# A change to a kernel

A Trainium2 kernel in raw Bass. Each change is traced through the code before it is run; then its result is given, and at the end why.

## The inputs

From the reference program:

~~~python
D_MODEL = 1024
BATCH = 1
SEQ = 256
DEPTH = 1
DEC_BATCH = 8
DEC_SEQ = 4
PAST_LEN = 2048
PAGE_SIZE = 128
ML_H = 4
ML_DK = 128
ML_DV = 128
ML_W = ML_H * ML_DV
MLSTM_CHUNK = 64
GD_H = 4
GD_DK = 128
GD_DV = 128
GD_W = GD_H * GD_DV
GD_CONV_CH = 2 * GD_H * GD_DK + GD_W
CONV_W = 4
GDN_CHUNK = 64
XA_H = 4
XA_DH = 128
XA_W = XA_H * XA_DH
MEM_LEN = 256
N_GROUPS = 4
EXPERTS_PER_GROUP = 4
N_EXPERTS = N_GROUPS * EXPERTS_PER_GROUP
TOP_K_IN_GROUP = 2
D_EXPERT = 512
EPS = 1e-6
IN_SIZES = (ML_H * ML_DK, ML_H * ML_DK, ML_W, ML_H, ML_H, ML_W,
            GD_CONV_CH, GD_H, GD_H, GD_W,
            XA_W,
            D_MODEL, D_MODEL, D_MODEL)
N_IN = sum(IN_SIZES)
kernel_name = 'hybrid_mlstm_gdn_memxattn_hmoe_step'
~~~

The reference program's inputs, by name, type and shape:

~~~text
x_prompt: float32 [1, 256, 1024]
x_sample: float32 [8, 4, 1024]
mem_prompt: float32 [1, 256, 1024]
cache_mem_k: float32 [1, 8, 256, 4, 128]
cache_mem_v: float32 [1, 8, 256, 4, 128]
state_mlstm_C: float32 [1, 8, 4, 128, 128]
state_mlstm_n: float32 [1, 8, 4, 128]
state_mlstm_m: float32 [1, 8, 4]
state_gdn_S: float32 [1, 8, 4, 128, 128]
state_gdn_conv: float32 [1, 8, 3, 1536]
norm_mix: float32 [1, 1024]
w_in: float32 [1, 1024, 7696]
b_igate: float32 [1, 4]
b_fgate: float32 [1, 4]
mlstm_norm: float32 [1, 512]
conv_w: float32 [1, 4, 1536]
a_log: float32 [1, 4]
dt_bias: float32 [1, 4]
gdn_norm: float32 [1, 128]
mem_norm: float32 [1, 1024]
w_mem_kv: float32 [1, 1024, 1024]
w_br_mlstm: float32 [1, 512, 1024]
w_br_gdn: float32 [1, 512, 1024]
w_br_xattn: float32 [1, 512, 1024]
w_out: float32 [1, 1024, 1024]
norm_ffn: float32 [1, 1024]
w_router_group: float32 [1, 1024, 4]
b_router_group: float32 [1, 4]
w_router_expert: float32 [1, 1024, 16]
b_router_expert: float32 [1, 16]
w_exp_gate: float32 [1, 16, 1024, 512]
w_exp_up: float32 [1, 16, 1024, 512]
w_exp_down: float32 [1, 16, 512, 1024]
final_norm: float32 [1024]
~~~

## The kernel

This version passes the check below. Parts that the changes do not touch are left out, as marked.

~~~python
from contextlib import ExitStack
import numpy as np
import concourse.bass as bass
from concourse import mybir
F32 = mybir.dt.float32
I32 = mybir.dt.int32
ALU = mybir.AluOpType
ACT = mybir.ActivationFunctionType
AX = mybir.AxisListType
D = 1024
KD = D // 128
SEQ, NB, DS = 256, 8, 4
NS = NB * DS
T = SEQ + NS
TILES = [(0, 128), (128, 128), (SEQ, NS)]
# ... lines 16 to 25 left out
G, EG = 4, 4
E = G * EG
SLOTS = 64
EPS = 1e-6
NEG = -1e30
RING, UNIT = 6, 4096
# ... lines 32 to 35 left out
PASSES = -(-T // SLOTS)
# ... lines 37 to 45 left out
C_ID, C_NEGP, C_NEGS, C_LVL = 0, 128, 256, 288
C_SEL = C_LVL + LEVELS * 128
C_BROW = C_SEL + H * 128
C_BCOL = C_BROW + NB * NS
C_IOTA = C_BCOL + NB
C_TRI = C_IOTA + SLOTS
C_FIRST = C_TRI + 128
C_N = C_FIRST + 3 * EG
C_RST = C_N
# ... lines 55 to 61 stand in the diff
    t[:, C_ID:C_ID + 128] = s == l
    t[:, C_NEGP:C_NEGP + 128] = np.where((s // L == l // L) & (s <= l), 0, NEG)
    t[:NS, C_NEGS:C_NEGS + NS] = np.where((s // DS == l // DS) & (s <= l), 0, NEG)[:NS, :NS]
# ... lines 65 to 78 left out
def bc(ap, *shape):
    return ap.to_broadcast(list(shape))
def build(nc, a, out):
    ctx = ExitStack()
    def sb(name, *shape):
        return ctx.enter_context(nc.sbuf_tensor(name, list(shape), F32))
    def sem(name):
        return ctx.enter_context(nc.semaphore(name))
    ring = sb("ring", 128, RING, UNIT)
    cst = sb("cst", 128, C_N)
# ... lines 89 to 94 left out
    PS = ctx.enter_context(nc.psum_tensor("PS", [128, 8, 512], F32))
    ident = cst[:, C_ID:C_ID + 128]
# ... lines 97 to 107 left out
    def place(start, *shape):
        n = int(np.prod(shape[1:]))
        assert start + n <= ARENA, (start, shape)
        v = arena[0:shape[0], start:start + n]
        if len(shape) == 3:
            v = v.rearrange("p (a b) -> p a b", b=shape[2])
        if len(shape) == 4:
            v = v.rearrange("p (a b c) -> p a b c", b=shape[2], c=shape[3])
        return v, start + n
# ... lines 117 to 133 left out
    rst = tiny(128, 3)
    negmax = tiny(128, H)
    psumx = tiny(128, H)
    COL_RS, COL_W, COL_IW, COL_EN, COL_G, COL_B, COL_EG, COL_KD = range(8)
    full = [sem(f"full{b}") for b in range(8)]
    free = [sem(f"free{b}") for b in range(8)]
# ... lines 140 to 150 left out
    def dstep(ins):
        steps["dve"] += 1
        ins.then_inc(dve_step, 1)
        nc.vector.wait_ge(dve_step, steps["dve"])
# ... lines 155 to 158 left out
    S = {}
    def sg(name):
        if name not in S:
            S[name] = sem(name)
        return S[name]
# ... lines 164 to 189 left out
    B0 = p
# ... lines 191 to 195 left out
    M0 = p
# ... lines 197 to 263 left out
    kds = cst[0:NS, C_SEL:C_SEL + W]
    vns = cst[0:NS, C_LVL + 256:C_LVL + 256 + W]
# ... lines 266 to 268 left out
    Ss[3], q = spare(q, 128, NB, DH)
    vnb[1], q = spare(q, NS, NB, DH)
# ... lines 271 to 277 stand in the diff
    assert p <= PAIR_STEP
    x2T = hT[:, :, :]
    hg, p = place(M0, 128, KD, 4 * SLOTS)
    assert PAIR_STEP + UNIT <= M0 and p <= ARENA - 3 * D
# ... lines 282 to 288 stand in the diff
    actb = brT[0][:, :, :].rearrange("p a b -> p (a b)")[:, 512:1024].rearrange("p (a b) -> p a b", a=2)
    actT = [brT[0][:, :, :].rearrange("p a b -> p (a b)")[:, 256 * j:256 * j + 256] for j in range(2)]
    actT += [cst[:, C_LVL + 256 * j:C_LVL + 256 * j + 256] for j in range(2)]
    OUT_ORDER = ((0, 0), (0, 1), (2, 0), (2, 1), (1, 0), (1, 1))
    LAST_ORDER = (2, 0, 1)
# ... lines 294 to 305 stand in the diff
    rtmp = tiny(128, 3, 4)
    rt1 = tiny(128, 12, 3)
    msk = tiny(128, 3, E)
    not_in = tiny(128, 3, EG)[:, :, 0:2 * FIRST_PAIRS]
    first_rank = tiny(128, 3, EG)[:, :, 0:2 * FIRST_PAIRS]
    rkm = tiny(128, 3, E)
    le4 = tiny(128, 3, E)
# ... lines 313 to 339 left out
    for kind, j, n in (("br", 0, 0), ("gate", 0, 0), ("gate", 0, 1), ("gate", 2, 0), ("br", 2, 0), ("gate", 2, 1),
                       ("gate", 1, 0), ("gate", 1, 1), ("br", 1, 0)):
# ... lines 342 to 354 left out
    def unit(name):
        return ring[:, unit_no[name] % RING0, :]
    GROUP = [("xT", j, (5, 6, 7, 5)[j]) for j in range(4)] + [("gu", e, e % 2) for e in range(4)]
    GROUP += [("aT", e, 2) for e in range(4)] + [("dn", j, 3 + j % 2) for j in range(4)]
    g_uses, g_count = {}, [0] * 8
# ... lines 360 to 368 stand in the diff
                   for s_ in range(8)]
    def pair_no(kind, e, g):
        return 6 * g + G_PAIRS.index(("gu", e) if kind in "gu" else ("d", e // 2))
    def gslot(kind, e, g):
        return PAIR_SLOTS[pair_no(kind, e, g) % NPAIR] + ((kind == "u") if kind in "gu" else e % 2)
    def gunits(s_):
        if s_ < RING:
            return ring[:, s_:s_ + 2, :]
        return arena[:, 0:2 * PAIR_STEP].rearrange("p (a b) -> p a b", a=2)[:, :, 0:UNIT]
    def gunit(kind, e, g):
        s_ = gslot(kind, e, g)
        return ring[:, s_, :] if s_ < RING else arena[:, (s_ - RING) * PAIR_STEP:(s_ - RING) * PAIR_STEP + UNIT]
    def pair_rows(rows, pr_, g):
        r = SLOTS * (EG * g + 2 * pr_)
        return rows[r:r + 2 * SLOTS, :]
    def z_written(pr_, p, g):
        return sg(f"z_out{pr_}"), Z_SIGNALS[pr_] * p + 16 * g
    def gready(kind, e, p, g):
        s_ = gslot(kind, e, g)
        before = slot_before[s_] // RING0 + 1
# ... lines 389 to 395 stand in the diff
    def gtaken(kind, j, p, g):
        b, n = g_order(kind, j, p, g)
        return free[b], n
    def moved(kind, j, p, g):
        b, n = g_order(kind, j, p, g)
        return free[b], n + 1
    def gbank(kind, j):
        return PS[:, g_uses[(kind, j)][0], :]
    def gfull(kind, j):
        return full[g_uses[(kind, j)][0]]
    def gfree(kind, j):
        return free[g_uses[(kind, j)][0]]
# ... lines 408 to 413 left out
    def _(pe):
        def use(name, b):
            uses[name] = (b, count[b])
            if count[b]:
                pe.wait_ge(free[b], count[b])
# ... lines 419 to 434 left out
        pe.transpose(o[:, 0:NV], vrow, ident[0:NV, 0:NV]).then_inc(full[6], 1)
        pe.wait_ge(sg("xin4"), 16)
        turn_rows(4, (2, 3))
        def samples(o, src, chunks, w, done):
# ... lines 439 to 442 left out
            ins.then_inc(done, 1)
# ... lines 444 to 456 left out
        pe.wait_ge(*taken(("xT", 4, 1)))
# ... lines 458 to 485 left out
        pe.wait_ge(*taken(("xT", 2, 1)))
# ... lines 487 to 544 left out
        for t, (t0, n) in enumerate(TILES):
# ... lines 546 to 617 left out
        pe.transpose(o[0:NB * H + H, 0:128], nst, ident).then_inc(full[3], 1)
# ... lines 619 to 645 left out
        for t, (t0, n) in enumerate(TILES):
# ... lines 647 to 710 left out
        pe.transpose(o[:, 0:128], hcs, ident).then_inc(full[7], 1)
# ... lines 712 to 763 left out
        for t, (t0, n) in enumerate(TILES):
# ... lines 765 to 894 left out
        def turn_mixed(t, hf):
# ... lines 896 to 898 left out
            if t == 2:
                pe.transpose(o[:, 0:128], mixs[:, hf, :], ident).then_inc(full[hf], 1)
# ... lines 901 to 906 left out
        for nn in range(2):
# ... lines 908 to 934 left out
        def keep_busy(n):
            pe.wait_ge(free[3], count[3])
# ... lines 937 to 959 left out
        pe.wait_ge(sg("msk"), 1)
        pe.wait_ge(sg("ones"), 1)
        o = use("rank", 2)
        for t, (t0, n) in enumerate(TILES):
# ... lines 964 to 967 left out
        for u, (t0, n) in enumerate(TILES):
# ... lines 969 to 973 left out
        def pick_rows(pr_):
            pe.wait_ge(sg("h2p"), 3)
            pe.wait_ge(sg("pick"), pr_ + 1)
            for hf in range(2):
                pe.wait_ge(*gtaken("xT", 2 * pr_ + hf, 0, 0))
# ... lines 979 to 984 left out
                ins.then_inc(gfull("xT", 2 * pr_ + hf), 1)
        def turn_slots(pr_, p, g):
# ... lines 987 to 989 left out
            pe.wait_ge(*((sg(f"xg{pr_}"), 16 * (3 * p + g)) if g else
                         (sg(f"xf{pr_}"), 16 * (p + (pr_ >= FIRST_PAIRS)))))
            for hf in range(2):
                pe.wait_ge(*gtaken("xT", 2 * pr_ + hf, p, g))
                o = gbank("xT", 2 * pr_ + hf)
                for c in range(4):
                    ins = pe.transpose(o[:, 128 * c:128 * c + 128],
                                       xg[pr_][:, 512 * hf + 128 * c:512 * hf + 128 * c + 128], ident)
                ins.then_inc(gfull("xT", 2 * pr_ + hf), 1)
        def group(p, g):
            if g == 0:
                turn_slots(0, p, 0)
            for e in range(EG):
# ... lines 1003 to 1008 stand in the diff
                    turn_act(0, p, g)
                    turn_act(1, p, g)
                if e == 3 and g < G - 1:
                    turn_slots(1, p, g + 1)
# ... lines 1013 to 1019 stand in the diff
            pe.wait_ge(*gtaken("gu", e, p, g))
            o = gbank("gu", e)
            w = gunits(gslot("g", e, g))
            for k in range(KD):
                if e % 2 == 0 and k % 4 == 0:
                    pe.wait_ge(*moved("xT", e + k // 4, p, g))
# ... lines 1026 to 1030 left out
        def turn_act(e, p, g):
            pe.wait_ge(sg("act"), (4 * p + g) * 4 + (e + 1))
            pe.wait_ge(*gtaken("aT", e, p, g))
            o = gbank("aT", e)
# ... lines 1035 to 1044 stand in the diff
                    for x in range(2):
                        pe.wait_ge(*gready("d", 2 * pr_ + x, p, g))
                pe.wait_ge(*gtaken("dn", 2 * pr_ + nn, p, g))
                o = gbank("dn", 2 * pr_ + nn)
                for c in range(4):
                    hf, cc = c // 2, c % 2
                    for x in range(2):
                        w = gunit("d", 2 * pr_ + x, g)[:, D * c + 512 * nn:D * c + 512 * nn + 512]
                        ins = pe.matmul(o[64 * x:64 * x + 64, :],
                                        actT[2 * pr_ + x][:, 128 * cc + 64 * hf:128 * cc + 64 * hf + 64], w,
                                        start=(c == 0), stop=(c == 3))
                ins.then_inc(gfull("dn", 2 * pr_ + nn), 1)
# ... lines 1057 to 1065 left out
    def _(sp):
# ... lines 1067 to 1069 left out
        sp.dma_start(ident, a["table"][:, C_ID:C_ID + 128]).then_inc(sg("id_in"), 16)
        for j in (3, 4):
            sp.dma_start(xin[:, j, :], a["mem_prompt"][0, 128 * (j - 3):128 * (j - 2), :]).then_inc(sg(f"xin{j}"), 16)
        r = 0
        for x, n in ((a["norm_mix"][0], KD), (a["mem_norm"][0], KD), (a["mlstm_norm"][0], H),
                     (a["gdn_norm"][0], 1), (a["norm_ffn"][0], KD)):
            sp.dma_start(vrow[r:r + n, :], x.rearrange("(r c) -> r c", c=128)).then_inc(sg("vrow_in"), 16)
# ... lines 1077 to 1082 left out
        for j, (t0, n) in enumerate(TILES):
            x = a["x_prompt"][0, t0:t0 + n, :] if j < 2 else a["x_sample"].rearrange("b s d -> (b s) d")
            sp.dma_start(xin[0:n, j, :], x).then_inc(sg(f"xin{j}"), 16)
        load_unit(1, *units[1])
        sp.dma_start(cst[:, C_NEGP:C_N], a["table"][:, C_NEGP:C_N]).then_inc(sg("cst_in"), 16)
# ... lines 1088 to 1092 left out
        def last_reader(q, p):
            g, j = divmod(q, 6)
            kind, e = G_PAIRS[j]
            return gfilled("gu", e, p, g) if kind == "gu" else gfilled("dn", 2 * e + 1, p, g)
        def load_pair(q, p):
            first = isinstance(p, int)
            g, j = divmod(q, 6)
            kind, e = G_PAIRS[j]
# ... lines 1101 to 1106 stand in the diff
                sp.wait_ge(sg("Ss_out"), 16 * H)
            elif s_ == 6:
                sp.wait_ge(*filled(("hbT", 2)))
                sp.wait_ge(sg("kv_out"), 32)
            else:
                for x in (s_, s_ + 1):
                    sp.wait_ge(*filled(unit_last[units[slot_before[x]][0]]))
            for kd_, ex in ((("g", e), ("u", e)) if kind == "gu" else (("d", 2 * e), ("d", 2 * e + 1))):
# ... lines 1115 to 1120 left out
                if q == 6 * G - 1:
                    sp.dma_start(dst[:, :, 0:512], src[:, :, 0:512]).then_inc(sg("d_half"), 16)
                else:
                    sp.dma_start(dst, src).then_inc(ring_full[gslot(kd_, ex, g)], 16)
            if q == NPAIR - 1:
                sp.wait_ge(sg("x_out"), 96 * (p + 1))
                for pr_ in range(FIRST_PAIRS if first else 0, 2):
                    sp.dma_start(xg[pr_], pair_rows(xrows, pr_, 0)).then_inc(sg(f"xf{pr_}"), 16)
            if q == 6 * G - 1:
                for ex in (2, 3):
                    src = a["w_exp_down"][0, EG * g + ex].rearrange("(c p) n -> p c n", p=128)
                    dst = gunit("d", ex, g).rearrange("p (c n) -> p c n", c=4)
                    sp.dma_start(dst[:, :, 512:1024], src[:, :, 512:1024]) \
                        .then_inc(ring_full[gslot("d", ex, g)], 16)
# ... lines 1135 to 1144 stand in the diff
            if n >= RING0:
                sp.wait_ge(*filled(unit_last[units[n - RING0][0]]))
            load_unit(n, name, src)
            if unit_no["gout"] <= n < unit_no["gout"] + 2:
                r = 512 * (n - unit_no["gout"])
                sp.dma_start(xrows[r:r + 512, :].rearrange("(p c) n -> p c n", p=128), bc(zrow, 128, 4, D)) \
                    .then_inc(sg("zeroed"), 16)
        load_pairs(0)
        sp.wait_ge(sg("flag"), 1)
# ... lines 1154 to 1166 stand in the diff
        small_in = sg("small_in")
        for dst, src in ((bias4[:, 0:1], a["b_igate"][0]), (bias4[:, 1:2], a["b_fgate"][0]),
                         (bias4[:, 2:3], a["dt_bias"][0]), (bias4[:, 3:4], a["a_log"][0])):
            pool.dma_start(dst, src.rearrange("(n a) -> n a", a=1)).then_inc(small_in, 16)
        pool.dma_start(brb[:, 0:G], a["b_router_group"][0].partition_broadcast(128)).then_inc(small_in, 16)
        pool.dma_start(brb[:, G:20], a["b_router_expert"][0].partition_broadcast(128)).then_inc(small_in, 16)
        pool.dma_start(rset, a["table"][0:H, C_RST:C_RST + T]).then_inc(small_in, 16)
# ... lines 1174 to 1241 left out
        for t, (t0, n) in enumerate(TILES):
            x = a["x_prompt"][0, t0:t0 + n, :] if t < 2 else a["x_sample"].rearrange("b s d -> (b s) d")
            pool.dma_start(x2[0:n, t, :], x).then_inc(sg("x2_in"), 16)
# ... lines 1245 to 1247 left out
        pool.dma_start(gfin, a["final_norm"].partition_broadcast(128)).then_inc(sg("gfin_in"), 16)
        ticks = [0]
        def waited(p):
            if not isinstance(p, int):
                pool.wait_ge(sg("tick"), POOL_TICKS * (p - 1) + (ticks[0] + 1))
                pool.tensor_tensor(tick, ident[0:1, 0:1], ident[0:1, 0:1], ALU.mult).then_inc(sg("tick"), 1)
                ticks[0] += 1
        def scatter_rows():
            for t, (t0, n) in enumerate(TILES):
                for k in range(2):
# ... lines 1258 to 1271 stand in the diff
        def slots_group(p, g):
            if g == 0:
                pool.wait_ge(sg("x_out"), 96 * (p + 1))
                for pr_ in range(2):
                    pool.wait_ge(*gfilled("xT", 2 * pr_ + 1, p, 0))
                    read_slots(pr_, p, 1)
            for pr_ in range(2):
# ... lines 1279 to 1296 stand in the diff
        pool.wait_ge(sg("sid"), 1)
        scatter_rows()
        for g in range(G):
            slots_group(0, g)
        pool.wait_ge(sg("flag"), 1)
# ... lines 1302 to 1315 stand in the diff
    @block.scalar
    def _(act):
        def run(o, i, f, **kw):
            return act.activation(o, i, f, **kw)
        act.preload_act_table_set("natural_log_exp_and_others")
# ... lines 1321 to 1330 left out
        def copy_out(name, o, i, scale=1.0, wait=True):
            if wait:
                act.wait_ge(*filled(name))
            run(o, i, ACT.Copy, scale=scale).then_inc(freed(name), 1)
        def rows_out(name, t, o, scale, f=ACT.Copy, done=None):
# ... lines 1336 to 1338 left out
            else:
                for c in range(4):
                    ins = run(o[0:NS, t, 128 * c:128 * c + 128], bank_of((name, t))[NS * c:NS * c + NS, 0:128], f,
                              scale=scale)
            ins.then_inc(done or freed((name, t)), 1)
        for name, o in (("kvK", memk), ("kvV", memv)):
            for m in range(2):
                act.wait_ge(*filled((name, m)))
                act.mul(o[:, m, :], bank_of((name, m)), rstd[:, 3 + m:4 + m]).then_inc(freed((name, m)), 1)
# ... lines 1348 to 1352 left out
        run(ROW_B, bank_of("gates")[96:100, 0:T], ACT.Exp, scale=-1.0).then_inc(sg("rowB"), 1)
        act.wait_ge(sg("rowZ"), 1)
        astep(run(ROW_E, ROW_E, ACT.Exp))
        run(ROW_E, ROW_E, ACT.Ln, bias=1.0).then_inc(sg("rowL"), 1)
        for t, (t0, n) in enumerate(TILES):
            rows_out("q", t, q_t, 1.0)
        for t, (t0, n) in enumerate(TILES):
            rows_out("k", t, k_t, QSCALE)
        act.wait_ge(sg("rowX"), 1)
        run(STK_EN, ROW_M, ACT.Exp, scale=-1.0)
# ... lines 1363 to 1365 left out
        run(STK_KD, ROW_KD, ACT.Exp).then_inc(sg("rows"), 1)
        act.preload_act_table_set("exp_and_others")
        for t, (t0, n) in enumerate(TILES):
# ... lines 1369 to 1378 left out
        for t, (t0, n) in enumerate(TILES):
# ... lines 1380 to 1388 left out
            for h in range(H):
                ins = run(dx[0:n, h * n:(h + 1) * n], bank_of(("dl", t))[0:n, h * n:(h + 1) * n], ACT.Exp,
                          bias=cols[0:n, t, COL_RS, h:h + 1])
# ... lines 1392 to 1412 left out
            run(hs4[0:n, 4, :], hs4[0:n, 3, :], ACT.Exp, scale=-0.5).then_inc(sg("ms_r"), 1)
        act.wait_ge(*filled(("haT", 2)))
        run(rowG, ROW_G, ACT.Copy).then_inc(sg("rowG"), 1)
        copy_out("nT", nrow, bank_of("nT")[0:NB * H + H, 0:128])
        act.preload_act_table_set("exp_and_others")
        def gate_out(t):
# ... lines 1419 to 1422 left out
            run(gtmp[:, 0:wd], bank_of(("gout", t))[:, 0:wd], ACT.Tanh, scale=0.5).then_inc(sg("gout_e"), 1)
# ... lines 1424 to 1429 left out
        for t, (t0, n) in enumerate(TILES):
# ... lines 1431 to 1436 left out
        for t, (t0, n) in enumerate(TILES):
# ... lines 1438 to 1446 left out
        for i in range(2):
# ... lines 1448 to 1450 left out
            for h in range(H):
                name = ("xs", i, h // 2)
                ins = run(pr[:, h, :], bank_of(name)[:, MEM * (h % 2):MEM * (h % 2) + MEM], ACT.Exp,
                          bias=negmax[:, h:h + 1], accum_out=psumx[:, h:h + 1])
# ... lines 1455 to 1490 left out
        for t, (t0, n) in enumerate(TILES):
# ... lines 1492 to 1499 left out
            run(hs4[0:n, 2:4, :], hs4[0:n, 0:2, :], ACT.Exp, scale=-0.5).then_inc(sg("gss_r"), 1)
# ... lines 1501 to 1506 left out
            for h in range(H):
                ins = run(dG[0:n, h * n:(h + 1) * n], bank_of(("dG", t))[0:n, h * n:(h + 1) * n], ACT.Exp,
                          bias=cols[0:n, t, COL_G, h:h + 1])
# ... lines 1510 to 1537 left out
            run(hs4[0:n, 7, :], hs4[0:n, 6, :], ACT.Exp, scale=-0.5).then_inc(sg("gs_r"), 1)
# ... lines 1539 to 1541 left out
        for nn in range(2):
# ... lines 1543 to 1547 left out
        def rms_x2(t, n, where):
            astep(run(where[0:n, :], x2[0:n, t, :], ACT.Square, accum_out=rst[0:n, t:t + 1]))
            astep(run(rst[0:n, t:t + 1], rst[0:n, t:t + 1], ACT.Ln, scale=1.0 / D, bias=EPS))
            run(rst[0:n, t:t + 1], rst[0:n, t:t + 1], ACT.Exp, scale=-0.5).then_inc(sg("rst"), 1)
        act.preload_act_table_set("natural_log_exp_and_others")
        for i, t in enumerate((0, 2, 1)):
# ... lines 1554 to 1557 left out
            act.wait_ge(sg("rst"), i + 1)
            act.mul(h2p[0:n, t, :].rearrange("p (c f) -> p f c", c=KD), x2[0:n, t, :].rearrange("p (f c) -> p f c", c=KD),
                    rst[0:n, t:t + 1]).then_inc(sg("h2p"), 1)
        act.wait_ge(sg("lge"), 1)
        run(rtmp, rtmp, ACT.Exp).then_inc(sg("lge_r"), 1)
        act.wait_ge(sg("top"), 1)
        run(rt1[:, 5, :], rt1[:, 4, :], ACT.Exp).then_inc(sg("top_r"), 1)
        act.preload_act_table_set("exp_and_others")
        def group(p, g):
            it = 4 * p + g
            def half_sigmoid(e):
                act.wait_ge(*gfilled("gu", e, p, g))
                act.wait_ge(sg("ea_free"), it * 4 + (e + 1))
                run(ea[:, e % 2, :], gbank("gu", e)[:, 0:256], ACT.Tanh, scale=0.5).then_inc(sg("ea"), 1)
            def act_out(e):
                act.wait_ge(*gfilled("aT", e, p, g))
                if g or not isinstance(p, int):
                    act.wait_ge(*gfilled("dn", 2 * (e // 2) + 1, p, g - 1))
# ... lines 1576 to 1605 stand in the diff
        cp = dve.tensor_copy
        marks = [0]
        def mark(sem_, n=1):
            marks[0] = (marks[0] + 1) % NSCRAP
            dve.memset(scrap[:, marks[0]:marks[0] + 1], 0.0).then_inc(sem_, n)
        dve.wait_ge(*filled("vec"))
        cp(vecT, bank_of("vec")[:, 0:NV]).then_inc(freed("vec"), 1)
        dve.wait_ge(*taken("vec"))
        for j in (3, 4, 0, 1, 2):
            n = NS if j == 2 else 128
            if j == 0:
                for i, (_, m) in enumerate(TILES):
                    dve.wait_ge(sg("rstd"), i + 1)
                    ts(xin[0:m, i, :], xin[0:m, i, :], rstd[0:m, i:i + 1], None, ALU.mult).then_inc(sg("x_norm"), 1)
            for hf in range(2):
# ... lines 1621 to 1623 left out
                dve.wait_ge(*filled(("xT", j, hf)))
                tt(dst, bank_of(("xT", j, hf))[:, 0:4 * n].rearrange("p (c l) -> p c l", c=4),
                   bc(vecT[:, g0:g0 + 4].unsqueeze(2), 128, 4, n), ALU.mult).then_inc(freed(("xT", j, hf)), 1)
# ... lines 1627 to 1635 left out
        stt(ROW_E, ROW_Z, -1.0, ROW_Z, ALU.mult, ALU.min).then_inc(sg("rowZ"), 1)
# ... lines 1637 to 1670 left out
        for t, (t0, n) in enumerate(TILES):
# ... lines 1672 to 1687 left out
        for t, (t0, n) in enumerate(TILES):
# ... lines 1689 to 1697 left out
        for t, (t0, n) in enumerate(TILES):
# ... lines 1699 to 1704 left out
        for t, (t0, n) in enumerate(TILES):
# ... lines 1706 to 1730 left out
        for t, (t0, n) in enumerate(TILES):
# ... lines 1732 to 1739 left out
            cp(qwx[:, 0:H * n], bank_of(("qwT", t))[:, 0:H * n]).then_inc(freed(("qwT", t)), 1)
# ... lines 1741 to 1756 left out
            if t < 2:
# ... lines 1758 to 1763 left out
                if t == 1:
                    cp(nst[:, NB * H:], Cp[:, :, DH]).then_inc(sg("Cp"), 1)
            else:
# ... lines 1767 to 1780 left out
                for h in range(H):
# ... lines 1782 to 1790 left out
                    cp(nst[:, h:NB * H:H], Cs[:, h, :, DH]).then_inc(sg("Cs"), 1)
# ... lines 1792 to 1819 left out
            tt(brT[0][:, :, t0:t0 + n], bank_of(("haT", t))[:, 0:H * n].rearrange("p (h l) -> p h l", h=H),
               bc(vecT[:, V_ML:V_ML + H].unsqueeze(2), 128, H, n), ALU.mult).then_inc(freed(("haT", t)), 1)
# ... lines 1822 to 1861 left out
        for i in range(2):
# ... lines 1863 to 1870 left out
            tt(pr, pr, bc(psumx.unsqueeze(2), 128, H, MEM), ALU.mult).then_inc(sg("pr"), 1)
# ... lines 1872 to 1875 left out
            cp(prT[:, 1, :], bank_of(("prT", i, 1))).then_inc(freed(("prT", i, 1)), 1)
# ... lines 1877 to 1887 left out
        ts(pr[:, 0, :], pr[:, 0, :], psumx[:, 0:1], None, ALU.mult).then_inc(sg("pr"), 1)
# ... lines 1889 to 1901 left out
        def merge_out(j, nn, t):
# ... lines 1903 to 1909 left out
            stt(dst, s, 1.0, o, ALU.add, ALU.mult).then_inc(freed(("mb", j, nn, t)), 1)
# ... lines 1911 to 1926 left out
        def masked_values(h):
            if h >= 2:
                dve.wait_ge(*filled(("So2", h - 2, 1)))
            tt(vnb[h % 2], bc(vns[:, 128 * h:128 * h + 128].unsqueeze(1), NS, NB, DH),
               bc(cst[0:NS, C_BCOL:C_BCOL + NB].unsqueeze(2), NS, NB, DH), ALU.mult).then_inc(sg("vnb"), 1)
# ... lines 1932 to 1942 left out
        for t, (t0, n) in enumerate(TILES):
# ... lines 1944 to 1971 left out
            cp(kbT[:, 0:H * n], bank_of(("kbT", t))[:, 0:H * n]).then_inc(freed(("kbT", t)), 1)
            dve.wait_ge(*filled(("qdT", t)))
            cp(qdT[:, 0:H * n], bank_of(("qdT", t))[:, 0:H * n]).then_inc(freed(("qdT", t)), 1)
# ... lines 1975 to 2060 left out
        for nn in range(2):
# ... lines 2062 to 2073 left out
        def add_out(t, nn):
            name = (("out", nn), t)
            dve.wait_ge(*filled(name))
            if t < 2:
                xx = x2[:, t, 512 * nn:512 * nn + 512]
                ins = tt(xx, xx, bank_of(name), ALU.add)
            else:
                for c in range(4):
                    xx = x2[0:NS, t, 512 * nn + 128 * c:512 * nn + 128 * c + 128]
# ... lines 2083 to 2091 left out
        for t, nn in OUT_ORDER[0:4]:
# ... lines 2093 to 2102 left out
        dve.wait_ge(sg("rst"), 3)
        dve.wait_ge(*filled("lg"))
        for t, (t0, n) in enumerate(TILES):
# ... lines 2106 to 2109 left out
        first = cst[:, C_FIRST:C_FIRST + 3 * EG]
# ... lines 2111 to 2118 left out
        tt(rtmp, LG[:, :, 0:G], w4(rt1[:, 0, :]), ALU.subtract).then_inc(sg("lge"), 1)
# ... lines 2120 to 2128 left out
        tt(rt1[:, 4, :], rt1[:, 2, :], rt1[:, 1, :], ALU.subtract).then_inc(sg("top"), 1)
        dstep(tt(oh2, oh1, oh3, ALU.add))
        tt(by_group(msk), bc(oh2.unsqueeze(2), 128, 3, G, EG), chosen, ALU.mult).then_inc(sg("msk"), 1)
# ... lines 2132 to 2139 left out
        def slot_ids(p, step):
# ... lines 2141 to 2144 left out
            step(tt(sidf, rank2, slot0, ALU.add))
            tt(sid[:, :], sidf, past, ALU.add).then_inc(sg("sid"), 1)
        def pass_weights(step):
            for k in range(2):
                ins = ts(w_in_pass.rearrange("p (t k) -> p k t", k=2)[:, k, :],
                         past.rearrange("p (t k) -> p k t", k=2)[:, k, :], 0.0, None, ALU.is_equal)
            step(ins)
            for k in range(2):
# ... lines 2153 to 2158 stand in the diff
        for t, (t0, n) in enumerate(TILES):
            ins = tt(first_rank[0:n, t, :], bank_of("rank")[0:n, E * t:E * t + 2 * FIRST_PAIRS], not_in[0:n, t, :], ALU.add)
        dstep(ins)
        for pr_ in range(FIRST_PAIRS):
            tt(pick[pr_].rearrange("p t (e j) -> p t e j", e=2),
               bc(cst[:, C_IOTA:C_IOTA + SLOTS].unsqueeze(1).unsqueeze(1), 128, 3, 2, SLOTS),
               bc(first_rank[:, :, 2 * pr_:2 * pr_ + 2].unsqueeze(3), 128, 3, 2, SLOTS), ALU.is_equal) \
                .then_inc(sg("pick"), 1)
        for t, (t0, n) in enumerate(TILES):
# ... lines 2168 to 2173 left out
        cp(flag[0:1, 0:1], rt1[0:1, 11, 0:1]).then_inc(sg("flag"), 1)
        mark(freed("rank"), 1)
        dve.wait_ge(sg("lge_r"), 1)
        dstep(dve.tensor_reduce(rt1[:, 3, :], rtmp, AX.X, ALU.add))
        dstep(dve.reciprocal(rt1[:, 3, :], rt1[:, 3, :]))
        dve.wait_ge(sg("top_r"), 1)
        dstep(ts(rt1[:, 6, :], rt1[:, 5, :], 1.0, None, ALU.add))
        dstep(dve.reciprocal(rt1[:, 6, :], rt1[:, 6, :]))
        dstep(tt(rt1[:, 6, :], rt1[:, 6, :], rt1[:, 3, :], ALU.mult))
# ... lines 2183 to 2208 stand in the diff
                stt(ee, ee, 1.0, gbank("gu", e)[:, 0:256], ALU.add, ALU.mult).then_inc(sg("silu"), 1)
                dve.wait_ge(sg("silu"), it * 4 + (e + 1))
                if e >= 2:
                    dve.wait_ge(*gfilled("aT", e - 2, p, g))
                stt(ab, ee, 0.5, gbank("gu", e)[:, 256:512], ALU.mult, ALU.mult).then_inc(sg("act"), 1)
                dve.wait_ge(sg("act"), it * 4 + (e + 1))
                mark(gfree("gu", e), 1)
                mark(sg("ea_free"), 1)
                if e == 0 and g == 0:
# ... lines 2218 to 2230 stand in the diff
            with dve.Fori(1, PASSES) as p:
                done = [0]
                def pass_step(ins):
# ... lines 2234 to 2260 stand in the diff
         ("C_p", (1, 1, H, DH, DH)), ("n_p", (1, 1, H, DH)), ("m_p", (1, 1, H)), ("S_p", (1, 1, H, DH, DH)),
         ("conv_p", (1, 1, HIST, CCH)),
         ("C_s", (1, NB, H, DH, DH)), ("n_s", (1, NB, H, DH)), ("m_s", (1, NB, H)), ("S_s", (1, NB, H, DH, DH)),
# ... lines 2264 to 2280 left out
~~~

## The check

Each version is built for the chip and then run in the instruction-level simulator with its race detector on. The run must end, and the outputs must be finite and agree with the reference within bounds. A version can fail by a data race, a semaphore race, a deadlock, NaN or inf, wrong values, a read of memory that it has not written, or a refusal by the build. The simulator fills memory that was never written with NaN and refuses most reads of bytes that still belong to an earlier tile. The race detector takes semaphore waits and drains, with what follows from them, as order. Queue order serves between TensorE's matmuls and transposes, except in the row-tile case below; on another engine it does not order a compute instruction's write after an earlier compute instruction's read, whatever the distance. It also counts as data races, when nothing orders them, two engines on one PSUM bank and 32-partition quadrant, reads included; two matmuls from different row tiles of one tiling mode into one bank and quadrant; and two Pool instructions in which different Q7 cores both read or both write the same 16 partitions, the cores being counted from each operand's start partition. A wait on an engine's compute instruction covers its earlier compute instructions. Most reads of SBUF or PSUM bytes last written under another tensor's name are refused, padding included.

## Change 1, to the kernel above

~~~diff
--- before.py
+++ after.py
@@ -55,7 +55,7 @@
 C_Z = C_RST + T
 C_ALL = C_Z + D
 NONE = 4096.0
-PASS_STEPS, POOL_TICKS = 13, 15
+PASS_STEPS, POOL_TICKS = 15, 16
 def constants():
     t = np.zeros((128, C_ALL), np.float32)
     s, l = np.arange(128)[:, None], np.arange(128)[None, :]
@@ -271,7 +271,7 @@
     x2, p = place(ARENA - 3 * D, 128, 3, D)
     sid = ctx.enter_context(nc.sbuf_tensor("sid", [128, 6], mybir.dt.uint32))
     xrows = nc.dram_tensor("moe_in", (E * SLOTS, D), F32, kind="Internal").ap()
-    zrows = nc.dram_tensor("moe_out", (E * SLOTS, D), F32, kind="Internal").ap()
+    zrows = nc.dram_tensor("moe_out", ((E - EG) * SLOTS, D), F32, kind="Internal").ap()
     hT_flat = hT[:, :, :].rearrange("p a b -> p (a b)")
     PAIR_STEP = B1
     h2p, p = place(B0, 128, 3, D)
@@ -282,7 +282,13 @@
     xg0, p = place(UNIT, 128, D)
     assert p <= B0
     xg = [xg0, hT_flat[:, 0:D]]
-    gat = ring[:, 0:2, :].rearrange("p a b -> p (a b)")[:, 0:6 * D].rearrange("p (t k n) -> p t k n", t=3, k=2)
+    turned_w = [place(UNIT + D + T * j, 128, T)[0] for j in range(2)]
+    assert UNIT + D + 2 * T <= B0
+    last_w = [hT_flat[:, 2 * D:2 * D + EG * SLOTS], place(B0 + 3 * D, 128, EG * SLOTS)[0],
+              place(PAIR_STEP + UNIT, NS, EG * SLOTS)[0]]
+    assert B0 + 3 * D + EG * SLOTS <= PAIR_STEP and PAIR_STEP + UNIT + EG * SLOTS <= M0
+    yrows = ring[:, 4:6, :].rearrange("p a b -> p (a b)")[:, 0:3 * D].rearrange("p (t n) -> p t n", t=3)
+    scaled = [xg[0][:, 0:512], xg[0][:, 512:1024], xg[1][:, 0:512]]
     gfin = cst[:, C_LVL + 512:C_LVL + 512 + D]
     assert C_LVL + 512 + D <= C_BCOL
     outp = [hT_flat[:, D:2 * D], brT[2][:, :, :].rearrange("p a b -> p (a b)")[:, 0:D]]
@@ -294,12 +300,15 @@
     route = brT[1][:, :, :].rearrange("p a b -> p (a b)")
     sel = route[:, 0:6 * E].rearrange("p (t k e) -> p t k e", t=3, k=2)
     prod = route[:, 6 * E:12 * E].rearrange("p (t k e) -> p t k e", t=3, k=2)
-    slot0, rank2, past, sidf, w_in_pass = (route[:, 12 * E + 8 * j:12 * E + 8 * j + 6] for j in range(5))
+    slot0, rank2, past, sidf, w_in_pass, w_low = (route[:, 12 * E + 8 * j:12 * E + 8 * j + 6] for j in range(6))
     ea = route[:, 256:768].rearrange("p (a b) -> p a b", a=2)
     FIRST_PAIRS = 2
     pick = [route[:, 768:768 + 6 * SLOTS].rearrange("p (t n) -> p t n", t=3),
             place(UNIT + D, 128, 3, 2 * SLOTS)[0]][0:FIRST_PAIRS]
     LG = tiny(128, 3, 20)
+    half_ss, half_bias, half_ss2 = (LG[:, :, j] for j in range(3))
+    last_cmb = LG[:, :, 4:8]
+    last_rank = LG[:, :, 8:12]
     oh = tiny(128, 3, 4)
     oh1 = tiny(128, 3, 4)
     oh2 = tiny(128, 3, 4)
@@ -360,9 +369,15 @@
     for kind, j, b in GROUP:
         g_uses[(kind, j)] = (b, g_count[b])
         g_count[b] += 1
+    LAST = [("pT", 0, 5), ("pT", 1, 6), (("y", 0), 0, 7), (("y", 0), 1, 5), (("y", 0), 2, 6),
+            (("y", 1), 0, 0), (("y", 1), 1, 1), (("y", 1), 2, 2)]
+    l_uses, l_count = {}, [0] * 8
+    for kind, j, b in LAST:
+        l_uses[(kind, j)] = (b, l_count[b])
+        l_count[b] += 1
     g_base = [0] * 8
     G_PAIRS = [("gu", 0), ("gu", 1), ("gu", 2), ("gu", 3), ("d", 0), ("d", 1)]
-    Z_SIGNALS = (16 * G, 16 * (G - 1))
+    Z_SIGNALS = (16 * (G - 1), 16 * (G - 1))
     PAIR_SLOTS = [6, 4, 2, 0]
     NPAIR = len(PAIR_SLOTS)
     slot_before = [max((n for n in range(NU) if n % RING0 == s_), default=-1) if s_ < RING0 else -1
@@ -389,7 +404,25 @@
         return ring_full[s_], p * (16 * 6 * G // NPAIR) + 16 * (before + pair_no(kind, e, g) // NPAIR + 1)
     def g_order(kind, j, p, g):
         b, n = g_uses[(kind, j)]
-        return b, (4 * p + g) * g_count[b] + (g_base[b] + n)
+        return b, p * (4 * g_count[b] + l_count[b]) + (g * g_count[b] + g_base[b] + n)
+    def l_order(kind, j, p):
+        b, n = l_uses[(kind, j)]
+        return b, p * (4 * g_count[b] + l_count[b]) + (4 * g_count[b] + g_base[b] + n)
+    def lfilled(kind, j, p):
+        b, n = l_order(kind, j, p)
+        return full[b], n + 1
+    def ltaken(kind, j, p):
+        b, n = l_order(kind, j, p)
+        return free[b], n
+    def lmoved(kind, j, p):
+        b, n = l_order(kind, j, p)
+        return free[b], n + 1
+    def lbank(kind, j):
+        return PS[:, l_uses[(kind, j)][0], :]
+    def lfull(kind, j):
+        return full[l_uses[(kind, j)][0]]
+    def lfree(kind, j):
+        return free[l_uses[(kind, j)][0]]
     def gfilled(kind, j, p, g):
         b, n = g_order(kind, j, p, g)
         return full[b], n + 1
@@ -1003,6 +1036,8 @@
                 gate_up(e, p, g)
                 if e == 1 and g == 0:
                     turn_slots(1, p, 0)
+                if e == 0 and g == G - 1:
+                    turn_weights(p)
                 if e == 1 and g < G - 1:
                     turn_slots(0, p, g + 1)
                 if e == 2:
@@ -1013,7 +1048,35 @@
             turn_act(2, p, g)
             down(0, p, g)
             turn_act(3, p, g)
-            down(1, p, g)
+            if g < G - 1:
+                down(1, p, g)
+                return
+            for nn in range(2):
+                to_tokens(0, nn, p)
+            for nn in range(2):
+                down(1, p, g, (nn,))
+                to_tokens(1, nn, p)
+        def turn_weights(p):
+            pe.wait_ge(sg("last_w"), p + 1)
+            for pr_ in range(2):
+                pe.wait_ge(*ltaken("pT", pr_, p))
+                o = lbank("pT", pr_)
+                for t, (t0, n) in enumerate(TILES):
+                    ins = pe.transpose(o[:, t0:t0 + n], last_w[t][0:n, 128 * pr_:128 * pr_ + 128], ident[0:n, 0:n])
+                ins.then_inc(lfull("pT", pr_), 1)
+        def to_tokens(pr_, nn, p):
+            pe.wait_ge(*lmoved("pT", pr_, p))
+            pe.wait_ge(*moved("dn", 2 * pr_ + nn, p, G - 1))
+            if (pr_, nn) == (1, 1):
+                pe.wait_ge(sg("dn_half"), p + 1)
+            for t in LAST_ORDER:
+                t0, n = TILES[t]
+                if pr_ == 0:
+                    pe.wait_ge(*ltaken(("y", nn), t, p))
+                ins = pe.matmul(lbank(("y", nn), t)[0:n, :], turned_w[pr_][:, t0:t0 + n],
+                                outp[pr_][:, 512 * nn:512 * nn + 512], start=(pr_ == 0), stop=(pr_ == 1))
+                if pr_:
+                    ins.then_inc(lfull(("y", nn), t), 1)
         def gate_up(e, p, g):
             pe.wait_ge(*gready("g", e, p, g))
             pe.wait_ge(*gready("u", e, p, g))
@@ -1035,10 +1098,10 @@
             for c in range(2):
                 ins = pe.transpose(o[:, 128 * c:128 * c + 128], actb[:, e % 2, 128 * c:128 * c + 128], ident)
             ins.then_inc(gfull("aT", e), 1)
-        def down(pr_, p, g):
+        def down(pr_, p, g, halves=(0, 1)):
             for e in (2 * pr_, 2 * pr_ + 1):
                 pe.wait_ge(*moved("aT", e, p, g))
-            for nn in range(2):
+            for nn in halves:
                 if (g, pr_, nn) == (G - 1, 1, 0):
                     pe.wait_ge(sg("d_half"), 32 * (p + 1))
                 else:
@@ -1101,6 +1164,8 @@
             s_ = PAIR_SLOTS[q % NPAIR]
             if q >= NPAIR:
                 sp.wait_ge(*last_reader(q - NPAIR, p))
+            elif not first and s_ == 4:
+                sp.wait_ge(sg("passed"), p)
             elif not first:
                 sp.wait_ge(*last_reader(q - NPAIR + 6 * G, p - 1))
             elif s_ == 4:
@@ -1135,10 +1200,6 @@
         def load_pairs(p):
             for q in range(1 if isinstance(p, int) else 0, 6 * G):
                 load_pair(q, p)
-            for nn in range(2):
-                sp.wait_ge(*moved("dn", 2 + nn, p, G - 1))
-                sp.dma_start(pair_rows(zrows, 1, G - 1)[:, 512 * nn:512 * nn + 512],
-                             outp[1][:, 512 * nn:512 * nn + 512]).then_inc(sg("z_last"), 16)
         for n, (name, src) in enumerate(units[2:], 2):
             if n == NU - 1:
                 load_pair(0, 0)
@@ -1154,13 +1215,14 @@
         most = sp.value_load(flag[0:1, 0:1], min_val=0, max_val=T)
         with sp.If(most > SLOTS):
             with sp.Fori(1, PASSES) as p:
-                sp.wait_ge(sg("added"), p)
                 load_pairs(p)
+            sp.wait_ge(sg("passed"), PASSES)
         for i, t in enumerate(LAST_ORDER):
             t0, n = TILES[t]
             y = out["y_prompt"][0, t0:t0 + n, :] if t < 2 else out["y_sample"].rearrange("b s d -> (b s) d")
             sp.wait_ge(sg("y"), i + 1)
-            sp.dma_start(y, x2[0:n, t, :]).then_inc(sg("y_out"), 16)
+            sp.wait_ge(sg("y_first"), i + 1)
+            sp.dma_start(y, yrows[0:n, t, :]).then_inc(sg("y_out"), 16)
         sp.wait_ge(sg("y_out"), 48)
     @block.gpsimd
     def _(pool):
@@ -1258,14 +1320,19 @@
                     pool.indirect_dma_start(xrows, bass.IndirectOffsetOnAxis(sid[0:n, 2 * t + k:2 * t + k + 1], 0),
                                             h2p[0:n, t, :], None, bounds_check=E * SLOTS - 1, oob_is_err=False) \
                         .then_inc(sg("x_out"), 16)
-        def gather_rows(signal):
-            for t in LAST_ORDER:
+        def gather_rows(p):
+            for pr_ in range(2):
+                pool.wait_ge(*gfilled("xT", 2 * pr_ + 1, p, G - 1))
+            for i, t in enumerate(LAST_ORDER):
                 n = TILES[t][1]
+                if i or not isinstance(p, int):
+                    pool.wait_ge(sg("rows_added"), 3 * p + i)
+                waited(p)
                 for k in range(2):
-                    pool.indirect_dma_start(gat[0:n, t, k, :], None, zrows,
+                    pool.indirect_dma_start(xg[k][0:n, :], None, zrows,
                                             bass.IndirectOffsetOnAxis(sid[0:n, 2 * t + k:2 * t + k + 1], 0),
-                                            bounds_check=E * SLOTS - 1, oob_is_err=False) \
-                        .then_inc(sg(f"{signal}{t}"), 16)
+                                            bounds_check=(E - EG) * SLOTS - 1, oob_is_err=False) \
+                        .then_inc(sg("rows_in"), 16)
         def read_slots(pr_, p, g):
             waited(p)
             pool.dma_start(xg[pr_], pair_rows(xrows, pr_, g)).then_inc(sg(f"xg{pr_}"), 16)
@@ -1279,18 +1346,16 @@
                 if g + 2 < G:
                     pool.wait_ge(*gfilled("xT", 2 * pr_ + 1, p, g + 1))
                     read_slots(pr_, p, g + 2)
+            if g == G - 1:
+                for pr_ in range(2):
+                    pool.wait_ge(sg(f"z_out{pr_}"), Z_SIGNALS[pr_] * (p + 1))
+                gather_rows(p)
+                return
             for pr_ in range(2):
-                if (g, pr_) == (G - 1, 1):
-                    continue
                 for nn in range(2):
                     pool.wait_ge(*moved("dn", 2 * pr_ + nn, p, g))
                 waited(p)
                 pool.dma_start(pair_rows(zrows, pr_, g), outp[pr_]).then_inc(sg(f"z_out{pr_}"), 16)
-            if g == G - 1:
-                for pr_ in range(2):
-                    pool.wait_ge(sg(f"z_out{pr_}"), Z_SIGNALS[pr_] * (p + 1))
-                pool.wait_ge(sg("z_last"), 32 * (p + 1))
-                waited(p)
         pool.memset(tick, 0.0).then_inc(sg("tick"), 1)
         pool.wait_ge(sg("zeroed"), 32)
         pool.wait_ge(sg("h2p"), 3)
@@ -1302,14 +1367,12 @@
         most = pool.value_load(flag[0:1, 0:1], min_val=0, max_val=T)
         with pool.If(most > SLOTS):
             with pool.Fori(1, PASSES) as p:
-                gather_rows("gat")
                 pool.wait_ge(sg("sid"), p + 1)
                 waited(p)
                 scatter_rows()
                 for g in range(G):
                     slots_group(p, g)
                 assert ticks[0] == POOL_TICKS
-        gather_rows("last")
         for s, n in (("Ss_out", 16 * H), ("kv_out", 32), ("memk_out", 32), ("m_out", 32), ("n_out", 32), ("tail_out", 32),
                      ("gfin_in", 16), ("wr_in", 32)):
             pool.wait_ge(sg(s), n)
@@ -1576,30 +1639,66 @@
                 run(actT[e], gbank("aT", e)[:, 0:256], ACT.Copy).then_inc(gfree("aT", e), 1)
             def down_out(pr_):
                 act.wait_ge(*gfilled("dn", 2 * pr_, p, g))
-                if g or not isinstance(p, int):
+                if g:
                     act.wait_ge(*z_written(pr_, p, g))
+                elif not isinstance(p, int):
+                    act.wait_ge(*lfilled(("y", 0), LAST_ORDER[-1], p - 1))
                 run(outp[pr_][:, 0:512], gbank("dn", 2 * pr_), ACT.Copy).then_inc(gfree("dn", 2 * pr_), 1)
+            def weights_out(pr_):
+                act.wait_ge(*lfilled("pT", pr_, p))
+                run(turned_w[pr_], lbank("pT", pr_)[:, 0:T], ACT.Copy).then_inc(lfree("pT", pr_), 1)
+            def norm(i, t):
+                n = TILES[t][1]
+                act.wait_ge(*lmoved(("y", 1), t, p))
+                run(yrows[0:n, t, 0:512], x2[0:n, t, 512:1024], ACT.Square, accum_out=half_ss2[0:n, t:t + 1]) \
+                    .then_inc(sg("norm_step"), 1)
+                act.wait_ge(sg("norm_step"), 6 * p + (2 * i + 1))
+                act.wait_ge(sg("half_bias"), p + 1)
+                run(rst[0:n, t:t + 1], half_ss2[0:n, t:t + 1], ACT.Ln, scale=1.0 / D, bias=half_bias[0:n, t:t + 1]) \
+                    .then_inc(sg("norm_step"), 1)
+                act.wait_ge(sg("norm_step"), 6 * p + (2 * i + 2))
+                run(rst[0:n, t:t + 1], rst[0:n, t:t + 1], ACT.Exp, scale=-0.5).then_inc(sg("last_rst"), 1)
+            def first_out(t, done):
+                n = TILES[t][1]
+                act.wait_ge(sg("last_rst"), 3 * p + done)
+                act.wait_ge(sg("scaled"), 3 * p + done)
+                act.mul(yrows[0:n, t, 0:512], scaled[t][0:n, :], rst[0:n, t:t + 1]).then_inc(sg("y_first"), 1)
             for e in range(3):
                 half_sigmoid(e)
+                if e == 0 and g == G - 1:
+                    weights_out(0)
+                    weights_out(1)
             act_out(0)
             act_out(1)
             half_sigmoid(3)
+            if g == G - 1:
+                act.preload_act_table_set("natural_log_exp_and_others")
             act_out(2)
             down_out(0)
             act_out(3)
             down_out(1)
+            if g == G - 1:
+                for t in LAST_ORDER:
+                    n = TILES[t][1]
+                    act.wait_ge(*lmoved(("y", 0), t, p))
+                    ins = run(yrows[0:n, t, 512:1024], x2[0:n, t, 0:512], ACT.Square, accum_out=half_ss[0:n, t:t + 1])
+                    ins.then_inc(sg("half_ss"), 1)
+                act.wait_ge(*gfilled("dn", 3, p, g))
+                run(outp[1][:, 512:768], gbank("dn", 3)[:, 0:256], ACT.Copy).then_inc(sg("dn_half"), 1)
+                for i, t in enumerate(LAST_ORDER):
+                    norm(i, t)
+                    if i:
+                        first_out(LAST_ORDER[i - 1], i)
+                first_out(LAST_ORDER[2], 3)
         for g in range(G):
             group(0, g)
         act.wait_ge(sg("flag"), 1)
         most = act.value_load(flag[0:1, 0:1], min_val=0, max_val=T)
         with act.If(most > SLOTS):
             with act.Fori(1, PASSES) as p:
+                act.preload_act_table_set("exp_and_others")
                 for g in range(G):
                     group(p, g)
-        act.preload_act_table_set("natural_log_exp_and_others")
-        for i, t in enumerate(LAST_ORDER):
-            act.wait_ge(sg("x3"), i + 1)
-            rms_x2(t, TILES[t][1], xg[0])
     @block.vector
     def _(dve):
         tt, ts, stt = dve.tensor_tensor, dve.tensor_scalar, dve.scalar_tensor_tensor
@@ -2153,6 +2252,7 @@
                 ins = tt(w_in_pass.rearrange("p (t k) -> p k t", k=2)[:, k, :],
                          w_in_pass.rearrange("p (t k) -> p k t", k=2)[:, k, :], rt1[:, 6 + k, :], ALU.mult)
             step(ins)
+            step(stt(w_low, slot0, float((E - EG) * SLOTS), w_in_pass, ALU.is_lt, ALU.mult))
         dstep(dve.memset(first_rank, 0.0))
         dstep(ts(not_in, msk[:, :, 0:2 * FIRST_PAIRS], 0.0, NONE, ALU.is_equal, ALU.mult))
         dve.wait_ge(*filled("rank"))
@@ -2183,26 +2283,52 @@
         dstep(tt(rt1[:, 7, :], rt1[:, 6, :], rt1[:, 5, :], ALU.mult))
         pass_weights(dstep)
         mark(sg("ea_free"), 2)
-        def add_rows(t, signal, p, step):
+        def last_choices():
+            by_choice = rt1[:, 6:8, :].rearrange("p k t -> p t k")
+            last_sel = sel[:, :, :, E - EG:E]
+            lp = prod[:, :, :, 0:EG]
+            dstep(tt(lp, last_sel, bc(by_choice.unsqueeze(3), 128, 3, 2, EG), ALU.mult))
+            dstep(tt(last_cmb, lp[:, :, 0, :], lp[:, :, 1, :], ALU.add))
+            dstep(ts(last_rank, msk[:, :, E - EG:E], 0.0, NONE, ALU.is_equal, ALU.mult))
+            dstep(tt(last_rank, last_rank, rkm[:, :, E - EG:E], ALU.add))
+        def last_weights():
+            for t, (t0, n) in enumerate(TILES):
+                for e in range(EG):
+                    ins = ts(last_w[t][0:n, SLOTS * e:SLOTS * e + SLOTS], cst[0:n, C_IOTA:C_IOTA + SLOTS],
+                             last_rank[0:n, t, e:e + 1], last_cmb[0:n, t, e:e + 1], ALU.is_equal, ALU.mult)
+            ins.then_inc(sg("last_w"), 1)
+        def add_rows(i, p, step):
+            t = LAST_ORDER[i]
             n = TILES[t][1]
-            dve.wait_ge(sg(f"{signal}{t}"), 32 * p)
+            dve.wait_ge(sg("rows_in"), 96 * p + 32 * (i + 1))
             xx = x2[0:n, t, :]
-            step(stt(xx, gat[0:n, t, 0, :], w_in_pass[0:n, 2 * t:2 * t + 1], xx, ALU.mult, ALU.add))
-            ins = stt(xx, gat[0:n, t, 1, :], w_in_pass[0:n, 2 * t + 1:2 * t + 2], xx, ALU.mult, ALU.add)
-            if signal == "last":
-                ins.then_inc(sg("x3"), 1)
-            else:
-                step(ins)
+            for k in range(2):
+                step(stt(xx, xg[k][0:n, :], w_low[0:n, 2 * t + k:2 * t + k + 1], xx, ALU.mult, ALU.add))
+            mark(sg("rows_added"), 1)
+        def add_tokens(t, nn, p):
+            n = TILES[t][1]
+            xx = x2[0:n, t, 512 * nn:512 * nn + 512]
+            dve.wait_ge(*lfilled(("y", nn), t, p))
+            tt(xx, xx, lbank(("y", nn), t)[0:n, :], ALU.add).then_inc(lfree(("y", nn), t), 1)
+        def scale_first(t, p):
+            n = TILES[t][1]
+            dve.wait_ge(*lmoved(("y", 0), t, p))
+            tt(scaled[t][0:n, :], x2[0:n, t, 0:512], gfin[0:n, 0:512], ALU.mult).then_inc(sg("scaled"), 1)
         def slots_out(pr_, p, g):
             for hf in range(2):
                 j = 2 * pr_ + hf
                 dve.wait_ge(*gfilled("xT", j, p, g))
                 tt(hg[:, 4 * hf:4 * hf + 4, 128 * pr_:128 * pr_ + 128], gbank("xT", j).rearrange("p (c l) -> p c l", c=4),
                    bc(gffn[:, 4 * hf:4 * hf + 4].unsqueeze(2), 128, 4, 128), ALU.mult).then_inc(gfree("xT", j), 1)
-        def group(p, g):
+        def group(p, g, step):
             it = 4 * p + g
             if g == 0:
                 slots_out(0, p, 0)
+            if g == 1:
+                if isinstance(p, int):
+                    last_choices()
+                    dve.wait_ge(sg("gfin_in"), 16)
+                last_weights()
             for e in range(EG):
                 ee, ab = ea[:, e % 2, :], actb[:, e % 2, :]
                 dve.wait_ge(sg("ea"), it * 4 + (e + 1))
@@ -2218,13 +2344,34 @@
                     slots_out(1, p, 0)
                 if e % 2 and g < G - 1:
                     slots_out(e // 2, p, g + 1)
+                if e and g == G - 1:
+                    add_rows(e - 1, p, step)
             for pr_ in range(2):
+                if (g, pr_) == (G - 1, 1):
+                    for t in LAST_ORDER:
+                        add_tokens(t, 0, p)
+                    scale_first(LAST_ORDER[0], p)
                 dve.wait_ge(*gfilled("dn", 2 * pr_ + 1, p, g))
-                if g or not isinstance(p, int):
+                if g:
                     dve.wait_ge(*z_written(pr_, p, g))
-                cp(outp[pr_][:, 512:1024], gbank("dn", 2 * pr_ + 1)).then_inc(gfree("dn", 2 * pr_ + 1), 1)
+                c0 = 256 if (g, pr_) == (G - 1, 1) else 0
+                cp(outp[pr_][:, 512 + c0:1024], gbank("dn", 2 * pr_ + 1)[:, c0:512]).then_inc(gfree("dn", 2 * pr_ + 1), 1)
+            if g == G - 1:
+                for t in LAST_ORDER[1:]:
+                    scale_first(t, p)
+                dve.wait_ge(sg("half_ss"), 3 * p + 3)
+                ts(half_bias, half_ss, 1.0 / D, EPS, ALU.mult, ALU.add).then_inc(sg("half_bias"), 1)
+                for t in LAST_ORDER:
+                    add_tokens(t, 1, p)
+                for i, t in enumerate(LAST_ORDER):
+                    n = TILES[t][1]
+                    dve.wait_ge(sg("last_rst"), 3 * p + (i + 1))
+                    stt(yrows[0:n, t, 512:1024], x2[0:n, t, 512:1024], rst[0:n, t:t + 1], gfin[0:n, 512:1024],
+                        ALU.mult, ALU.mult).then_inc(sg("y"), 1)
+                dve.wait_ge(sg("y_first"), 3 * p + 3)
+                mark(sg("passed"), 1)
         for g in range(G):
-            group(0, g)
+            group(0, g, dstep)
         dve.wait_ge(sg("flag"), 1)
         most = dve.value_load(flag[0:1, 0:1], min_val=0, max_val=T)
         with dve.If(most > SLOTS):
@@ -2234,27 +2381,13 @@
                     done[0] += 1
                     ins.then_inc(sg("pass_step"), 1)
                     dve.wait_ge(sg("pass_step"), PASS_STEPS * (p - 1) + done[0])
-                for t in LAST_ORDER:
-                    add_rows(t, "gat", p, pass_step)
-                mark(sg("added"), 1)
                 pass_step(ts(rank2, rank2, -float(SLOTS), None, ALU.add))
+                pass_step(ts(last_rank, last_rank, -float(SLOTS), None, ALU.add))
                 slot_ids(p, pass_step)
                 pass_weights(pass_step)
+                for g in range(G):
+                    group(p, g, pass_step)
                 assert done[0] == PASS_STEPS
-                for g in range(G):
-                    group(p, g)
-        def final_norm(t):
-            n = TILES[t][1]
-            dve.wait_ge(sg("rst"), 4 + LAST_ORDER.index(t))
-            stt(x2[0:n, t, :], x2[0:n, t, :], rst[0:n, t:t + 1], gfin[0:n, :], ALU.mult, ALU.mult) \
-                .then_inc(sg("y"), 1)
-        add_rows(2, "last", 1, dstep)
-        add_rows(0, "last", 1, dstep)
-        dve.wait_ge(sg("gfin_in"), 16)
-        final_norm(2)
-        add_rows(1, "last", 1, dstep)
-        final_norm(0)
-        final_norm(1)
     ctx.close()
 _OUTS = [("y_prompt", (1, SEQ, D)), ("y_sample", (NB, DS, D)),
          ("mem_k", (1, 1, MEM, H, DH)), ("mem_v", (1, 1, MEM, H, DH)),
~~~

### Trace

1. Hunks in order.
- `PASS_STEPS, POOL_TICKS` become 15, 16.
- `zrows` shrinks to 768 rows.
- `gat` goes. New views: `turned_w` (arena), `last_w`, `yrows` (ring slot 4), `scaled` (on `xg`).
- New `w_low`; `half_ss`, `half_bias`, `half_ss2`, `last_cmb`, `last_rank` alias `LG`.
- `LAST` adds PSUM uses on banks 5, 6, 7, 5, 6, 0, 1, 2; `Z_SIGNALS` is (48, 48).
- `g_order` gains `l_count`; new `l*` helpers.
- PE: `turn_weights`, `to_tokens`, `down` by halves.
- SP: a `passed` wait for slot 4; the `z_last` stores and the `added` wait go; `y` is stored from `yrows`.
- Pool: `gather_rows(p)` into `xg`, semaphore `rows_in`.
- ACT: `weights_out`, `norm`, `first_out`, a split copy of bank `("dn", 3)`.
- DVE: `w_low`, `last_choices`, `last_weights`, `add_rows`, `add_tokens`, `scale_first`, a narrowed copy with `c0`.

2. Constants. `waited` calls in one pass: 1 before `scatter_rows`; g=0: 2+2+2; g=1: 2+2; g=2: 2; g=3: 3 in `gather_rows`. The total is 16, which matches. The same count on the old code gives 1+6+4+2+(1+1)=15, the old constant. DVE steps: the old 13 held 6 `add_rows` steps; the new code keeps 6 and adds `last_rank` and `w_low`, giving 15. Both asserts hold.

3. Bank counts. `g_count` per bank 0..7 is 2,2,4,2,2,2,1,1 and `l_count` is 1,1,1,0,0,2,2,1. Group uses take n below `4*g_count`, and `LAST` uses follow. On PE, slots of group g+1 are turned during group g, so all xT uses of group 3 come before `turn_weights` at g=3, e=0. Bank 5: `ltaken("pT",0)` needs `g_base`+8 frees, given by `slots_out(1,p,3)` in DVE's group 2. Bank 0 `("y",1),0` follows gu 2 of group 3, and bank 2 `("y",1),2` follows the fourth aT. Use order matches count order.

4. Could the last group deadlock? `to_tokens(0,0)` needs `lmoved("pT",0)` (ACT after `half_sigmoid(0)`) and `moved("dn",0)` (`down_out(0)`). `to_tokens(0,1)` needs `moved("dn",1)`, DVE's pr_=0 copy, which comes before `add_tokens`. `to_tokens(1,0)` needs `down_out(1)` and fills y0. DVE adds y0, and ACT squares it after `lmoved(("y",0),t)`. `down(1,p,g,(1,))` fills dn3, both engines copy, `dn_half` rises, and y1 fills. `add_rows` needs `rows_in`; pool needs `z_out` = 48(p+1), reached after group 2's stores. No cycle appears.

5. The accumulation in `to_tokens`. y0 sits on banks 7, 5, 6 and y1 on 0, 1, 2. Between `start` at pr_=0 and `stop` at pr_=1, PE writes only banks 3, 4 and other y banks. No `first_mm` lands on an open bank. All operands start at partition 0, so no row tiles differ. PE's FIFO order of matmuls covers the rest.

6. The split copy of `("dn",3)`. In `GROUP`, `("dn", j, 3 + j % 2)` puts j=3 on bank 4. `gbank` returns `PS[:, 4, :]`, all 128 partitions.
ACT at g=3:
`act.wait_ge(*gfilled("dn", 3, p, g))`
`run(outp[1][:, 512:768], gbank("dn", 3)[:, 0:256], ACT.Copy).then_inc(sg("dn_half"), 1)`
DVE at (g, pr_) = (3, 1):
`dve.wait_ge(*gfilled("dn", 2 * pr_ + 1, p, g))`, then with `c0 = 256`
`cp(outp[pr_][:, 512 + c0:1024], gbank("dn", 2 * pr_ + 1)[:, c0:512])`.
Both read bank 4, partitions 0–127, at disjoint columns. Both are released by the same value, `full[4]` ≥ `g_base[4]`+3·2+1+1 at p=0.

7. Does anything order ACT's read before DVE's? Before its copy DVE waits on `lfilled(("y",0),t)` (PE), `lmoved(("y",0),2)` (its own adds), `gfilled("dn",3)` (PE) and `z_written(1,p,3)` (pool stores of groups 0–2). `dn_half` is waited on only by PE in `to_tokens(1,1)`, which follows `moved("dn",3)`, that is DVE's copy itself. DVE's `half_ss` wait comes after the copy. No such edge exists.

8. Does anything order DVE's read before ACT's? ACT waits on `lmoved(("y",0),t)`, raised by `add_tokens(t,0)`, which DVE issues before the copy; a wait covers earlier instructions only. Then it waits on `gfilled("dn",3)` from PE, and PE reached `down(1,p,g,(1,))` without waiting on that copy. This direction is open too. The Trainium skill's page "PSUM — Partial Sum Buffer" states that two different engines on one bank and quadrant collide, reads against reads included, even at disjoint columns. The check counts exactly this as a data race. It lies in pass 0, outside `If(most > SLOTS)`, so every input reaches it. A second gap follows: only DVE's copy increments `gfree("dn",3)`.

9. Earlier places, semaphores. `rows_in`: DVE waits for 32, 64, 96. Pool issues tile i only after `rows_added` ≥ i, which follows the wait for 32i, so only one tile's two DMAs are in flight and the full count is awaited. That closes it. For `z_out`, each store of groups 1 and 2 waits on `moved("dn",…)`, which follows `z_written` of the previous group.

10. Gather into `xg`. Pool waits on `gfilled("xT",1 or 3,p,3)`, so PE's transposes have read `xg`. Rows with `sid` ≥ 768 are skipped by `bounds_check` with `oob_is_err=False`, and `xg` keeps the finite rows loaded earlier. `w_low` is 0 there through `slot0 is_lt 768`. `rows_added` comes from a `mark` after `step`, which waits for the add to complete. `scaled` overwrites `xg` after the stepped `add_rows(2)`; the last gather has landed by then. Closed.

11. `turned_w` overlaps `pick[1]` at `UNIT + D`. `weights_out` waits on `lfilled("pT")`, which is later on PE than `pick_rows`. `last_w[0]` lies at columns 2048–2304 of `hT_flat`, whose size 8·288 is 2304, so it just fits, beside `outp[0]` at 1024–2048. The PSUM read `[:, 0:288]` is fully written by the three transposes. `last_w[1]` and `last_w[2]` depend on `B0`, `B1` and `M0`, whose lines are left out.

12. `LG` aliases. The last printed DVE read of `LG` precedes many `dstep` waits, so `last_choices` is ordered. `half_bias` reads all 128 partitions of `half_ss`, while ACT writes only rows 0–31 for t=2. Whether `LG` rows 32–127 of tile 2 were written is decided in left-out lines, but the passing `tt(rtmp, LG[:, :, 0:G], …)` reads those same cells, so they are readable. This read comes after the copy of step 6 anyway.

13. `yrows` in slot 4. Pair q uses `PAIR_SLOTS[q % 4]`; the last with slot 4 is q=21, `("gu",3)` of group 3. ACT's `half_sigmoid(3)` waited on `gfilled("gu",3)` before the Squares write `yrows`. q=22 and q=23 use slots 2 and 0. Inside ACT, `first_out(t)` overwrites the `norm` scratch after the `norm_step` waits. DVE's final write follows `last_rst`, which covers ACT's earlier Square. The next pass's load of q=1 waits on `passed`. These close.

14. Weighing. The counts build, no deadlock shows, and the new accesses before the end of group 3 close. The ACT and DVE reads of bank 4 in steps 6–8 are unordered on every schedule and are reached in pass 0. The forecast is a data race, a PSUM bank conflict on `("dn", 3)`.

Verdict before the run: it fails with a data race (chance of passing: 6 in 100).

### Result

The version failed with a data race.

~~~text
PsumBankConflict: PSUM bank conflict (core 0): DVE READ(PS) and the earlier Activation READ(PS) both use PSUM bank 4, partitions 0-31, and nothing orders them: the earlier instruction is Activation instruction #308 and engine DVE is only synchronized with Activation instructions through #304.
Prior Instruction I-5581 : ACT Activation wait:S[full4]>=38 out=[dt.float32@brT2_set+512:[[1152, 128], [1, 256]]] in=[dt.float32@PS_set+2048:[[4096, 128], [1, 256]], 0, 1, 0] func=ActivationFunctionType.Copy  update:S[dn_half]++1
Current Instruction I-7284 : DVE TensorCopy wait:S[z_out1]>=48 out=[dt.float32@brT2_set+768:[[1152, 128], [1, 256]]] in=[dt.float32@PS_set+2304:[[4096, 128], [1, 256]]]  update:S[free4]++1
~~~

## Trying a fix

Steps 6 to 8 found this fault: Activation #308 (I-5581) and DVE I-7284 read bank 4 unordered, DVE knowing Activation only through #304. DVE must wait for `dn_half` before its copy; its `free4` increment then also covers the other read.

~~~diff
--- before.py
+++ after.py
@@ -2352,4 +2352,5 @@
                         add_tokens(t, 0, p)
                     scale_first(LAST_ORDER[0], p)
+                    dve.wait_ge(sg("dn_half"), p + 1)
                 dve.wait_ge(*gfilled("dn", 2 * pr_ + 1, p, g))
                 if g:
~~~

The wait puts DVE's read of bank 4 after ACT's, and `free4` after both. No cycle arises: before `dn_half` ACT needs only the y0 adds, which DVE issues earlier, and PE's `("dn", 3)`, which does not need this copy. `dn_half` rises once a pass, so `p + 1` fits. The risk is a second fault in the normalisation, the stores or a later pass; their printed waits appear to close. Chance of passing: 80 in 100.

The patched version passed the check.

The run confirms that the added wait closes the conflict and that no second fault shows in the simulator; the patched version was not run on a chip.

The patch cures the fault and keeps the split. It gives up the overlap of the two copies, and PE's `dn_half` wait now repeats what `moved("dn", 3)` implies.

"ACT needs only the y0 adds" is too narrow: `down_out(1)` also waits for `z_written`. The stores it counts precede group 3's copies, so still no cycle arises.

## Why change 1 failed

Two different engines may not use one PSUM bank and quadrant unordered, reads and disjoint columns included. The message and the Trainium skill's page "PSUM — Partial Sum Buffer" agree on this. Before the change DVE alone read `("dn", 3)`, in one copy.

A chip would be harmed when the reads overlap: the page reports `PSUM_COLLISION`, status 1004 and mostly wrong read data (not run here).

The trace in hindsight. The forecast before the first run was right; steps 6–8 decided it.

Step 8 is false in "A second gap follows". PE's `pe.wait_ge(sg("dn_half"), p + 1)` in `to_tokens` precedes every later write to bank 4, so ACT's read was already covered there. In the patched version DVE's increment of `gfree("dn", 3)` follows that read as well.

Step 10 is too narrow in giving `slot0 is_lt 768` as the reason that `w_low` is 0. Where `past` is not 0, `w_in_pass`, the other factor of `w_low`, is 0, also for a `slot0` below 768.

Step 11's size 8·288 for `hT_flat` was a guess, as that shape is left out. Steps 11 and 12 rested on left-out lines; the patched version keeps that code, and its pass settles those doubts for the simulator only.

To carry over. When two engines use one PSUM bank and quadrant, as in an evacuation split by columns between ACT and DVE, look for waits, direct or through another engine, that put one access after the other; a shared wait on PE's fill semaphore orders neither reader against the other.
